# A change to a kernel

A Trainium2 kernel in raw Bass. Each change is traced through the code before it is run; then its result is given, and at the end why.

## The inputs

From the reference program:

~~~python
D_MODEL = 1024
BATCH = 1
SEQ = 256
DEPTH = 1
DEC_BATCH = 8
DEC_SEQ = 8
PAST_LEN = 2048
PAGE_SIZE = 128
MIX_WIDTH = D_MODEL
MOBA_HEADS = 8
MOBA_HEAD_DIM = 64
D_MOBA = MOBA_HEADS * MOBA_HEAD_DIM
MOBA_BLOCK = 256
MOBA_TOPK = 3
Q_BLOCK = 32
ROPE_THETA = 500000.0
ROPE_DIMS = MOBA_HEAD_DIM // 4
GLA_HEADS = 4
GLA_DK = 64
GLA_DV = 128
D_GLA_K = GLA_HEADS * GLA_DK
D_GLA = GLA_HEADS * GLA_DV
GLA_GATE_RANK = 16
GLA_GATE_NORM = 16.0
GLA_CHUNK = 64
D_FF = 2816
N_SUBLAYERS = 3
ALPHA = (2.0 * DEPTH) ** 0.25
BETA = (8.0 * DEPTH) ** -0.25
LN_EPS = 1e-5
RMS_EPS = 1e-6
MIX_COLS = (D_MOBA, D_MOBA, D_MOBA, D_GLA_K, D_GLA_K, D_GLA, D_GLA, GLA_GATE_RANK)
MIX_SPLITS = tuple(int(s) for s in np.cumsum(MIX_COLS)[:-1])
D_MIX_IN = int(sum(MIX_COLS))
kernel_name = 'hybrid_moba_gla_macaron_step'
_drawn_inputs = setup_inputs
def setup_inputs(seed: int = 0) -> dict:
    key = jax.random.key(seed)
    ks = jax.random.split(key, 21)
    n_pages = PAST_LEN // PAGE_SIZE
    n_phys = (DEC_BATCH * n_pages * 5) // 4
    def nrm(k, shape, scale):
        return jax.random.normal(k, shape, jnp.float32) * scale
    page_table = jax.random.permutation(ks[5], n_phys)[:DEC_BATCH * n_pages]
    page_table = page_table.reshape(DEC_BATCH, n_pages).astype(jnp.int32)
    return {
        'x_prompt': nrm(ks[0], (BATCH, SEQ, D_MODEL), 1.0),
        'x_sample': nrm(ks[1], (DEC_BATCH, DEC_SEQ, D_MODEL), 1.0),
        'cache_k': nrm(ks[2], (DEPTH, n_phys, PAGE_SIZE, MOBA_HEADS, MOBA_HEAD_DIM), 1.0),
        'cache_v': nrm(ks[3], (DEPTH, n_phys, PAGE_SIZE, MOBA_HEADS, MOBA_HEAD_DIM), 1.0),
        'state_gla': nrm(ks[4], (DEPTH, DEC_BATCH, GLA_HEADS, GLA_DK, GLA_DV), 1.0),
        'page_table': page_table,
        'c_prompt': nrm(ks[6], (BATCH, D_MODEL), 1.0),
        'c_sample': nrm(ks[7], (DEC_BATCH, D_MODEL), 1.0),
        'w_ada': nrm(ks[8], (DEPTH, D_MODEL, 3 * N_SUBLAYERS * D_MODEL), 0.5 * D_MODEL ** -0.5),
        'b_ada': nrm(ks[9], (DEPTH, 3 * N_SUBLAYERS * D_MODEL), 0.01),
        'ln_g': 1.0 + nrm(ks[10], (DEPTH, N_SUBLAYERS, D_MODEL), 0.01),
        'ln_b': nrm(ks[11], (DEPTH, N_SUBLAYERS, D_MODEL), 0.01),
        'w_ffn1_in': nrm(ks[12], (DEPTH, D_MODEL, 2 * D_FF), D_MODEL ** -0.5),
        'w_ffn1_out': nrm(ks[13], (DEPTH, D_FF, D_MODEL), BETA * D_FF ** -0.5),
        'w_mix_in': nrm(ks[14], (DEPTH, D_MODEL, D_MIX_IN), D_MODEL ** -0.5),
        'w_gk_up': nrm(ks[15], (DEPTH, GLA_GATE_RANK, D_GLA_K), GLA_GATE_RANK ** -0.5),
        'b_gk': nrm(ks[16], (DEPTH, D_GLA_K), 0.1),
        'gla_norm_g': 1.0 + nrm(ks[17], (DEPTH, GLA_DV), 0.01),
        'w_mix_out': nrm(ks[18], (DEPTH, MIX_WIDTH, D_MODEL), BETA * MIX_WIDTH ** -0.5),
        'w_ffn2_in': nrm(ks[19], (DEPTH, D_MODEL, 2 * D_FF), D_MODEL ** -0.5),
        'w_ffn2_out': nrm(ks[20], (DEPTH, D_FF, D_MODEL), BETA * D_FF ** -0.5),
    }
def setup_inputs(seed=0):
    import zlib
    import numpy as np
    out = dict(_drawn_inputs(seed))
    spreads = {}
    factors = {'ln_g': 3.106, 'gla_norm_g': 200.0, 'cache_v': 15.89, 'ln_b': 5.512, 'cache_k': 4.979}
    for name, (base, spread) in spreads.items():
        noise = np.random.default_rng([zlib.crc32(name.encode()), seed]).standard_normal(out[name].shape)
        drawn = base * np.exp(spread * noise) if base else spread * noise
        out[name] = __import__('jax').numpy.asarray(drawn.astype(out[name].dtype))
    for name, factor in factors.items():
        out[name] = (out[name] * factor).astype(out[name].dtype)
    return out
~~~

## The kernel

This version passes the check below. Parts that the changes do not touch are left out, as marked.

~~~python
from contextlib import ExitStack
import numpy as np
import concourse.bass as bass
from concourse import mybir
F32 = mybir.dt.float32
F32R = mybir.dt.float32r
I32 = mybir.dt.int32
ALU = mybir.AluOpType
ACT = mybir.ActivationFunctionType
X_AXIS = mybir.AxisListType.X
P = 128
D = 1024
KT = D // P
S = 256
NB, T = 8, 8
NS = NB * T
# ... lines 17 to 21 left out
HP = H // 2
GH, GK, GV = 4, 64, 128
GP = GH // 2
# ... lines 25 to 32 left out
NM = 9
NC = 1 + NB
# ... lines 35 to 53 left out
    if MO <= n < MO + 2:
        return 32
    return 32 * sum(1 for m in range(n % R, n + 1, R) if not MO <= m < MO + 2)
def is_ada(n):
# ... lines 58 to 63 stand in the diff
def wbuf(n):
    return WPOS[n] % 2
def before_refill(n):
    return WSLOTS[WPOS[n] - 2] + 1 if WPOS[n] >= 2 else 0
# ... lines 68 to 143 left out
    queue, last, buf, before = [(MI + x) % R for x in range(R)] + [IN_H], {}, [], []
# ... lines 145 to 175 left out
def v_index(i, bi, g):
    return 8 * i + 4 * bi + g
def shape_constants():
# ... lines 179 to 185 stand in the diff
    rot = np.zeros((P, P))
    for m in range(P):
        d = m % HD
# ... lines 189 to 192 left out
    parts["rot"] = rot
    half = 8
    inv = np.float32(500000.0) ** (-np.arange(half, dtype=np.float32) / np.float32(half))
    pos = np.concatenate([np.arange(S), np.tile(PAST + np.arange(T), NB)]).astype(np.float32)
    ang = (pos[None, :] * inv.astype(np.float32)[:, None]).astype(np.float32)
    cos, sin = np.ones((P, N)), np.zeros((P, N))
    for m in range(P):
        if m % HD < 16:
            cos[m], sin[m] = np.cos(ang[m % 8]), np.sin(ang[m % 8])
    parts["cos"], parts["sin"] = cos, sin
    q = p[:, None]
    c1 = np.where(np.arange(P)[None] <= q, 0.0, NEG)
    c2 = np.where(np.arange(S)[None] <= q + P, 0.0, NEG)
    parts["causal"] = np.concatenate([c1, c2], 1)
    c_, bi_, hh_, t_ = p // 32, p // 16 % 2, p // 8 % 2, p % 8
    own = np.full((P, NPAIR, NS), NEG)
# ... lines 209 to 212 left out
    parts["own"] = own.reshape(P, -1)
    f = np.arange(4 * HD)[None]
    parts["diag"] = ((f // P == bi_[:, None]) & (f // HD % 2 == hh_[:, None])).astype(float)
    f = np.arange(HP * 2 * T)[None]
    parts["sel"] = ((f // 16 == c_[:, None]) & (f // 8 % 2 == bi_[:, None]) & (f % 8 == t_[:, None])).astype(float)
    tie = (np.arange(NBLK)[None, :] < np.arange(NBLK)[:, None]).astype(float)
    parts["tie"] = np.broadcast_to(tie.reshape(1, -1), (P, NBLK * NBLK))
    reset = np.ones((P, N))
    reset[:, [0] + [S + T * b for b in range(NB)]] = 0.0
    parts["reset"] = reset
# ... lines 223 to 226 left out
    parts["gmask"] = np.stack(masks, 1).reshape(P, -1).astype(float)
    parts["bmask"] = (np.arange(NB)[None] == q // T).astype(float)
    at, out = {}, []
    w = 0
    for name, a in parts.items():
        at[name] = (w, w + a.shape[1])
# ... lines 233 to 235 left out
CAT, CTAB = shape_constants()
# ... lines 237 to 243 left out
NPRM = _r
def layer_kernel(nc, a, o):
    ctx = ExitStack()
    with ctx:
        def sb(name, shape, dt=F32, where=ctx):
            return where.enter_context(nc.sbuf_tensor(name, shape, dt))
        def sem(name):
            return ctx.enter_context(nc.semaphore(name))
        cst = sb("cst", [P, CTAB.shape[1]])
        def C(name, rows=P):
            lo, hi = CAT[name]
            return cst[0:rows, lo:hi]
# ... lines 256 to 262 left out
        PT = sb("PT", [P, NPAGE, P])
        X = sb("X", [P, KT, N])
        Z = sb("Z", [P, KT, N])
# ... lines 266 to 270 left out
        mod = sb("mod", [P, NM * KT, NC])
        cpk = sb("cpk", [P, KT, 32])
        arow = sb("arow", [P, 2, 256])
        affine = sb("affine", [P, KT, NC])
        prmT = sb("prmT", [P, NPRM])
# ... lines 276 to 302 left out
        B = [ctx.enter_context(nc.psum_tensor(f"B{i}", [P, 512], F32)) for i in range(8)]
# ... lines 304 to 322 left out
        def page_at(b, j):
            if b == IN_H:
                half = (pages_h, pages_l)[j // 2][:, HP:KT, :].rearrange("p c n -> p (c n)")
# ... lines 326 to 358 left out
        prob_own, PT_own, om = arow[:, 0, 0:P], arow[:, 0, P:2 * P], arow[:, 1, :]
# ... lines 360 to 365 left out
        own_mask = C("own").rearrange("p (i s) -> p i s", i=NPAIR)
        tie_mask = C("tie").rearrange("p (n m) -> p n m", n=NBLK)
        gmask = C("gmask").rearrange("p (l i) -> p l i", l=5)
        landed = [sem(f"landed_{i}") for i in range(R)]
        landed_mo = [sem(f"landed_mo_{i}") for i in range(2)]
        page_landed = [sem(f"page_landed_{i}") for i in range(GROUPS + 3)]
        hi_ready, lo_ready = sem("hi_ready"), sem("lo_ready")
        used = sem("used")
        s_c, s_prm, s_x, s_cst = sem("c_landed"), sem("prm_landed"), sem("x_landed"), sem("cst_landed")
        s_early = sem("early_cst_landed")
        s_gla, s_pg = sem("gla_landed"), sem("pages_landed")
        act_step, dve_step, pool_step = sem("act_step"), sem("dve_step"), sem("pool_step")
# ... lines 378 to 384 stand in the diff
        mean_ready, d_ready, sq_ready, sq_used = sem("mean_ready"), sem("d_ready"), sem("sq_ready"), sem("sq_used")
        std_ready = sem("std_ready")
        rg_hi, rg_lo, mi_sig = sem("rg_hi"), sem("rg_lo"), sem("mi_sig")
        roped, mod_ready = sem("roped"), sem("mod_ready")
        new_ready = sem("new_ready")
        ps_max, ps_exp, ps_norm, po_hi = sem("ps_max"), sem("ps_exp"), sem("ps_norm"), sem("po_hi")
        g_abs, g_ln, g_D, g_e, g_qk = sem("g_abs"), sem("g_ln"), sem("g_D"), sem("g_e"), sem("g_qk")
        g_eb, kd_diff, g_kd, kd_ready, att_ready = (sem("g_eb"), sem("kd_diff"), sem("g_kd"), sem("kd_ready"),
                                                    sem("att_ready"))
        go_sq, go_r, go_o, go_hi, go_done = sem("go_sq"), sem("go_r"), sem("go_o"), sem("go_hi"), sem("go_done")
        x_scaled, x_final, rows_zero = sem("x_scaled"), sem("x_final"), sem("rows_zero")
        sp_half, km_ready = sem("sp_half"), sem("km_ready")
        q_zero, q_ready, pad_zero = sem("q_zero"), sem("q_ready"), sem("pad_zero")
        tp_filled, tp_act, tp_dve = sem("tp_filled"), sem("tp_act"), sem("tp_dve")
        s_out, own_ready, bias_ready, exp_done = sem("s_out"), sem("own_ready"), sem("bias_ready"), sem("exp_done")
        rinv_ready, v_used, pv_out, om_ready = sem("rinv_ready"), sem("v_used"), sem("pv_out"), sem("om_ready")
        late_copied, mo_whole = sem("late_copied"), sem("mo_whole")
        o_hi, s_act, s_dve = sem("o_hi"), sem("s_act"), sem("s_dve")
        y_T, y_act, y_dve, y_stored, stored = sem("y_T"), sem("y_act"), sem("y_dve"), sem("y_stored"), sem("stored")
        MEAN, VAR = B[7][:, 0:N], B[3][:, 0:N]
        Y_BANKS = [B[4], B[5], B[6], B[0], B[1], B[2]]
        Y_GROUPS = [(half, t) for half in range(2) for t in range(3)]
# ... lines 407 to 425 left out
        def _(sp):
# ... lines 427 to 449 left out
            def load_wide(t, src, c):
# ... lines 451 to 453 left out
                for ks in (slice(0, 4), slice(4, 8)):
                    sp.dma_start(dst[:, ks, :], src[:, ks, bass.ds(c, 256)]).then_inc(landing(t.n0), 16)
            def load_ada(n):
                turn, half = divmod(ADA_AT[n], 2)
                pair = PAIR_AT[turn]
# ... lines 459 to 464 left out
            def load_ffn_in(t, src, c):
# ... lines 466 to 468 left out
                for h in range(2):
                    sp.dma_start(dst[:, h, :, :], src[:, :, h, bass.ds(c, P)]).then_inc(landed[t.n0 % R], 16)
# ... lines 471 to 553 left out
        def _(pe):
            ident = C("ident")
# ... lines 556 to 598 left out
            def early_slot(k):
                t = At(MO + k)
                vh, vl = split_view(wh, t.n0, "wide"), split_view(wl, t.n0, "wide")
                parts = [(c, 0, N) for c in range(HP, KT)] + [(c, 0, S) for c in range(HP)]
                wait_high(t)
                for h in range(2):
                    for c, lo, hi in parts:
                        out, w = B[MO_BANKS[k] + h][:, lo:hi], vh[:, c, h * P:(h + 1) * P]
                        pe.matmul(out, w, Hh[:, c, lo:hi], start=(c == HP), stop=False)
                        pe.matmul(out, w, Hl[:, c, lo:hi], start=False, stop=False)
                wait_low(t)
                for h in range(2):
                    for c, lo, hi in parts:
                        pe.matmul(B[MO_BANKS[k] + h][:, lo:hi], vl[:, c, h * P:(h + 1) * P], Hh[:, c, lo:hi],
# ... lines 613 to 622 left out
            def turn_late(k):
                pe.wait_ge(late_copied, k + 1)
                for h in range(2):
                    m = pe.matmul(B[MO_BANKS[k] + h][:, S:N], arow[0:NS, k, h * P:(h + 1) * P], ident[0:NS, 0:NS],
                                  start=False, stop=True)
                m.then_inc(mo_whole, 1)
            def hidden_slot(t, half, bank):
                vh, vl = split_view(wh, t.n0, "ffn_out"), split_view(wl, t.n0, "ffn_out")
                wait_high(t)
                ks = range(11 * half, 11 * half + 11)
                product(B[bank][:, 0:N], t, [vh[:, k, :] for k in range(11)], [vl[:, k, :] for k in range(11)],
                        [Gh[:, k, :] for k in ks], [Gl[:, k, :] for k in ks],
                        half == 0, half == 1, False).then_inc(used, 1)
# ... lines 636 to 654 stand in the diff
                    for j in range(4):
                        if j % 2 == 0:
                            pe.wait_ge(out_read, i * 2 + (read + j // 2 - 1))
                        hidden_slot(At(base + j, i, 4), j % 2, j // 2)
            def keep_busy(bank, n):
                for _ in range(n):
                    pe.matmul(bank[:, :], ident, cst[:, 0:512], start=True, stop=True)
            def norm_mean(s):
# ... lines 663 to 665 left out
                pe.matmul(MEAN, C("mean"), zsum[:, :], start=True, stop=False)
                pe.wait_ge(z_ready, KT * s + KT - 1)
                pe.matmul(MEAN, C("mean"), Z[:, KT - 2, :], start=False, stop=False)
                pe.wait_ge(z_ready, KT * s + KT)
                pe.matmul(MEAN, C("mean"), Z[:, KT - 1, :], start=False, stop=True).then_inc(mean_ready, 1)
            def norm_var(s):
                for j in range(4):
                    pe.wait_ge(sq_ready, 4 * s + j + 1)
                    for k in range(2):
                        m = pe.matmul(VAR, C("mean"), sq[:, j % 2, k, :], start=(j == 0 and k == 0),
                                      stop=(j == 3 and k == 1))
                    m.then_inc(sq_used, 1)
            def x_tile(k):
# ... lines 679 to 682 left out
                for t, (t0, tn) in enumerate(TILES):
                    m = pe.transpose(B[(2 + k) % 4][:, t0:t0 + tn], xn[0:tn, t, k * P:(k + 1) * P],
                                     ident[0:tn, 0:tn])
# ... lines 686 to 688 left out
            for k in range(KT):
                m = pe.transpose(B[0][:, NC * k:NC * (k + 1)], crow[:, k * P:(k + 1) * P], ident[0:NC, 0:NC])
            m.then_inc(c_T, 1)
            pe.wait_ge(c_ready, 1)
            for k in range(8):
                ada_slot(A1 + k)
                if k == 4:
                    pe.wait_ge(s_prm, 16 * len(PRM_ROWS))
                    pe.transpose(B[1][:, 0:NPRM], prow[:, :], ident[0:NPRM, 0:NPRM]).then_inc(prm_T, 1)
                    pe.wait_ge(s_x, 32)
                if k >= 4:
# ... lines 700 to 710 stand in the diff
                    pe.wait_ge(out_read, i * 2 + (READ["F1"] + j - 1))
                    if i == 0 and j == 0:
                        first_slot(At(F1), "ffn_in", 0, 0)
                    else:
# ... lines 715 to 722 stand in the diff
                ada_slot(A2 + k)
                if k == 1:
                    norm_mean(0)
# ... lines 726 to 733 stand in the diff
                n, m = FILL_AT[key], BEFORE[FILL_AT[key]]
                if m is not None:
                    if on_act(FILLS[m]):
# ... lines 737 to 748 left out
            def turn_keys(i, j, bi):
                at = wait_pages(("k", i, j, bi))
                for p in range(4):
                    bank = turn_bank(("k", i, j, bi, p))
                    for c in range(HP):
                        m = pe.transpose(bank[:, c * P:(c + 1) * P], at[p][:, c * P:(c + 1) * P], ident)
# ... lines 755 to 765 left out
            def own_scores(i):
                bank = turn_bank(("own", i))
                for bi in range(2):
                    for c in range(HP):
                        m = pe.matmul(bank[32 * c:32 * c + 32, 0:NS], Qz[:, 2 * i + bi, c, :], knew[:, c, :],
                                      start=(bi == 0), stop=(bi == 1))
                m.then_inc(tp_filled, 1)
            def turn_probs(i):
                for q in range(5):
                    bank = turn_bank(("p", i, q))
                    pe.wait_ge(exp_done, 9 * i + min(2 * q + 2, 9))
                    if q < 4:
                        for p in range(4):
                            at = (4 * q + p) * P
                            m = pe.transpose(bank[:, p * P:(p + 1) * P], prob[:, at:at + P], ident)
                    else:
                        m = pe.transpose(bank[:, 0:P], prob_own, ident)
                    m.then_inc(tp_filled, 1)
            def values(i, bi, g):
                out = B[OB][:, bi * P:(bi + 1) * P]
                at = wait_pages(("v", i, g, bi))
# ... lines 787 to 804 left out
            def pick_heads(i):
                bank = turn_bank(("pick", i))
# ... lines 807 to 811 left out
            def prompt_scores(h):
                bank = turn_bank(("ps", h))
# ... lines 814 to 816 left out
                pe.matmul(bank[:, P:3 * P], q[:, P:S], k_[:, 0:S], start=True, stop=True).then_inc(tp_filled, 1)
            def turn_prompt(h):
                bank = turn_bank(("pt", h))
# ... lines 820 to 823 left out
            def prompt_values(c):
                bank = turn_bank(("po", c))
# ... lines 826 to 833 left out
            def level(lv):
# ... lines 835 to 837 left out
                for t in tiles:
                    t0 = TILES[t][0]
                    i0 = t0 if lv < 5 else P
                    for h in range(GH):
                        rows = slice(GK * (h % 2), GK * (h % 2) + GK)
                        at = 256 * t + h // 2 * P
# ... lines 844 to 874 left out
            def group_mean(h):
                bank = turn_bank(("gm", h))
                pe.wait_ge(go_sq, h + 1)
                pe.matmul(bank[:, 0:N], C("gmean"), gsq[h], start=True, stop=True).then_inc(tp_filled, 1)
            def turn_kd():
                bank = turn_bank(("kd", 0))
                pe.wait_ge(kd_ready, 1)
                for t in range(2):
                    for c in range(GP):
                        m = pe.transpose(bank[:, 256 * t + c * P:256 * t + (c + 1) * P],
                                         tK[:, c, t * P:(t + 1) * P], ident)
                m.then_inc(tp_filled, 1)
                bank = turn_bank(("kd", 1))
                for c in range(GP):
                    m = pe.transpose(bank[0:NS, c * P:(c + 1) * P], tK[:, c, S:N], ident)
                m.then_inc(tp_filled, 1)
            def state_prompt():
                bank = turn_bank(("sp",))
                wait_act(("kd", 0))
                for c in range(GP):
                    cs = slice(c * 256, (c + 1) * 256)
                    for t in range(2):
                        m = pe.matmul(bank[:, cs], kdn[:, t, c * P:(c + 1) * P], vgn[:, t, cs], start=(t == 0),
                                      stop=(t == 1))
                m.then_inc(tp_filled, 1)
            def state_sample(b):
                bank = turn_bank(("ss", b))
                pe.wait_ge(km_ready, b + 1)
                for c in range(GP):
                    cs = slice(c * 256, (c + 1) * 256)
                    m = pe.matmul(bank[:, cs], kdm[:, b % 2, c * P:(c + 1) * P], vgn[0:NS, 2, cs],
                                  start=True, stop=True)
                m.then_inc(tp_filled, 1)
            def mix(k):
# ... lines 909 to 926 left out
                if k == 15:
                    state_prompt()
                if 16 <= k <= 19:
# ... lines 930 to 935 stand in the diff
                for k in range(KT):
                    pe.matmul(rg[0:RANK, 0:N], wrgh[:, k, :], Hh[:, k, :], start=(k == 0), stop=False)
                    pe.matmul(rg[0:RANK, 0:N], wrgh[:, k, :], Hl[:, k, :], start=False, stop=False)
                    m = pe.matmul(rg[0:RANK, 0:N], wrgl[:, k, :], Hh[:, k, :], start=False, stop=(k == KT - 1))
# ... lines 940 to 946 stand in the diff
            def rotate(c):
                pe.wait_ge(out_read, READ["MI"] + c // 2 + 1)
                pe.matmul(turn_bank(("rot", c))[:, 0:N], C("rot"), M[:, c, :], start=True, stop=True
                          ).then_inc(tp_filled, 1)
            def turn_back(name, base):
                for t, (t0, tn) in enumerate(TILES):
                    bank = turn_bank((name, t))
                    for x in range(4):
                        m = pe.transpose(bank[0:tn, x * P:(x + 1) * P], M[:, base + x, t0:t0 + tn], ident)
# ... lines 956 to 1080 left out
            keep_busy(B[2], 6)
            for n, (half, t) in enumerate(Y_GROUPS):
                t0, tn = TILES[t]
                for k in range(4 * half, 4 * half + 4):
                    if t == 0:
                        pe.wait_ge(x_final, k + 1)
                    m = pe.transpose(Y_BANKS[n][0:tn, (k % 4) * P:(k % 4 + 1) * P], X[:, k, t0:t0 + tn], ident)
                m.then_inc(y_T, 1)
        @block.scalar
        def _(act):
            step = Steps(act, act_step)
            def act_(out, in_, func=ACT.Copy, **kw):
                return act.activation(out, in_, func, **kw)
# ... lines 1094 to 1099 left out
            def round_input(s, lo=0, hi=KT):
                src = scaled if s else Z
                act.wait_ge(hs_ready, s + 1 + (1 if s or lo else 0))
                act_(Hh[:, lo:hi, S:N], src[:, lo:hi, S:N]).then_inc(hh_ready, 1)
                for k in range(lo, hi):
                    act.wait_ge(h_ready, KT * s + k + 1)
                    if s:
                        act_(Hh[:, k, 0:S], src[:, k, 0:S], ACT.Identity, bias=mod[:, 3 * s * KT + k, 0:1]
                             ).then_inc(hh_ready, 1)
                    else:
                        act_(Hh[:, k, 0:S], src[:, k, 0:S]).then_inc(hh_ready, 1)
# ... lines 1111 to 1116 left out
            def norm_root(s):
                act.wait_ge(sq_used, 4 * s + 4)
                act_(rstd[:, :], VAR, ACT.Sqrt, bias=C("eps")).then_inc(std_ready, 1)
            act.dma_start(crow[0:1, :], a["c_prompt"]).then_inc(s_c, 16)
            act.dma_start(crow[1:NC, :], a["c_sample"]).then_inc(s_c, 16)
# ... lines 1122 to 1124 left out
            act.wait_ge(c_T, 1)
            act.wait_ge(c_zero, 1)
            act_(cpk[:, :, 0:NC], B[0][:, 0:NC * KT].rearrange("p (k c) -> p k c", k=KT)).then_inc(c_ready, 1)
            def ada_rows(pair, last):
# ... lines 1129 to 1135 stand in the diff
                if k == 4:
                    ada_rows(2, A1 + 5)
                act.wait_ge(x_T, k + 1)
                act_(X[:, k, :], B[(2 + k) % 4][:, 0:N]).then_inc(x_copied, 1)
# ... lines 1140 to 1219 left out
            def level_exps(lv):
                act.wait_ge(g_D, lv + 1)
                ns = N if lv == 0 else S
                act_(tE[:, :, 0:ns], (tD if lv == 0 else tE)[:, :, 0:ns], ACT.Exp, scale=1 / 16).then_inc(act_step, 1)
# ... lines 1224 to 1226 left out
                act_(tD[:, :, 0:ns], tD[:, :, 0:ns], ACT.Exp, scale=-1 / 16).then_inc(g_e, 1)
            def mix(k):
# ... lines 1229 to 1236 left out
                if k == 4:
                    act_(eb, bb[:, :, S:N], ACT.Exp, scale=1 / 16).then_inc(g_eb, 1)
                if k == 13:
                    act.wait_ge(kd_diff, 1)
                    act_(tE[:, :, :], tD[:, :, :], ACT.Exp, scale=-1 / 16).then_inc(g_kd, 1)
# ... lines 1242 to 1251 left out
                if k == 15:
                    wait_fill(("sp",))
                    src = tb(("sp",)).rearrange("p (c h v) -> p c h v", c=GP, h=2)
                    act_(stp[0:GK, :, :], src[0:GK, :, 0, :]).then_inc(sp_half, 1)
                    act_(stp[GK:P, :, :], src[GK:P, :, 1, :]).then_inc(tp_act, 1)
                if k == 16:
                    act.wait_ge(tp_dve, dve_through(FILL_AT[("gm", GH - 1)]))
                    step(act_(gv, gv, ACT.Ln))
                    act_(gv, gv, ACT.Exp, scale=-0.5).then_inc(go_r, 1)
# ... lines 1261 to 1270 left out
            for n in range(12):
# ... lines 1272 to 1284 left out
                if n == 1:
                    act.wait_ge(g_abs, 1)
                    step(act_(tK[:, :, :], tE[:, :, :], ACT.Exp, scale=-1.0))
                    act_(tQ[:, :, :], tK[:, :, :], ACT.Ln, bias=1.0).then_inc(g_ln, 1)
# ... lines 1289 to 1398 left out
            for k in range(KT):
                act.wait_ge(x_scaled, k + 1)
                b = PRM_AT["ln_b"] + 2 * KT + k
                act_(X[:, k, :], X[:, k, :], ACT.Identity, bias=prmT[:, b:b + 1]).then_inc(x_final, 1)
            for n in Y_ON_ACT:
                half, t = Y_GROUPS[n]
                tn = TILES[t][1]
                act.wait_ge(y_T, n + 1)
                act_(xn[0:tn, t, 512 * half:512 * (half + 1)], Y_BANKS[n][0:tn, :]).then_inc(y_act, 1)
        @block.vector
        def _(dve):
# ... lines 1410 to 1412 left out
            def low(t):
                n = t.n0
                dve.wait_ge(hi_ready, t(split_through))
                if before_refill(n):
                    dve.wait_ge(used, before_refill(n))
# ... lines 1418 to 1427 stand in the diff
            def gate_vec(m, w):
                v = mod[:, m * KT:(m + 1) * KT, :]
                step(dve.tensor_scalar(v, v, 1.0, w, ALU.add, ALU.mult))
            def samples(m):
                return mod[:, m * KT:(m + 1) * KT, 1:NC].unsqueeze(3).broadcast_to([P, KT, NB, T])
            def fuse_affine(s):
                sc, sh = mod[:, (3 * s + 1) * KT:(3 * s + 2) * KT, :], mod[:, 3 * s * KT:(3 * s + 1) * KT, :]
                lo = (s - 1) * KT
                g, b = [prmT[:, PRM_AT[name] + lo:PRM_AT[name] + lo + KT].unsqueeze(2).broadcast_to([P, KT, NC])
                        for name in ("ln_g", "ln_b")]
                step(dve.tensor_tensor(affine[:, :, :], sc, b, ALU.mult))
                step(dve.tensor_tensor(sh, sh, affine[:, :, :], ALU.add))
                step(dve.tensor_tensor(sc, sc, g, ALU.mult))
            def modulate(s, lo=0, hi=KT):
                dst = scaled if s else Z
                ds = dst[:, lo:hi, S:N].rearrange("p k (b t) -> p k b t", b=NB)
                src = (Z if s else X)[:, lo:hi, S:N]
                if s:
                    r = rstd[:, S:N].unsqueeze(1).broadcast_to([P, KT, NS])
                    step(dve.tensor_tensor(dst[:, :, S:N], src, r, ALU.mult))
                    src = dst[:, :, S:N]
                step(dve.tensor_tensor(ds, src.rearrange("p k (b t) -> p k b t", b=NB), samples(3 * s + 1)[:, lo:hi],
                                       ALU.mult))
                dve.tensor_tensor(ds, ds, samples(3 * s)[:, lo:hi], ALU.add).then_inc(hs_ready, 1)
                def prompt(k):
                    sc = mod[:, (3 * s + 1) * KT + k, 0:1]
# ... lines 1454 to 1456 left out
                    else:
                        m = dve.tensor_scalar(dst[:, k, 0:S], X[:, k, 0:S], sc, mod[:, k, 0:1], ALU.mult, ALU.add)
                    m.then_inc(h_ready, 1)
                def rest(k):
                    dve.wait_ge(hh_ready, rounded(s, k))
                    hh = f32(Hh[:, k, 0:S])
                    if s:
                        m = dve.scalar_tensor_tensor(out=Hl[:, k, 0:S], in0=dst[:, k, 0:S],
                                                     scalar=mod[:, 3 * s * KT + k, 0:1], in1=hh, op0=ALU.add,
# ... lines 1466 to 1469 left out
                prompt(lo)
                prompt(lo + 1)
                dve.wait_ge(hs_ready, s + 1 + (1 if s or lo else 0))
                dve.wait_ge(hh_ready, rounded(s, lo) - 1)
                dve.tensor_tensor(Hl[:, lo:hi, S:N], dst[:, lo:hi, S:N], f32(Hh[:, lo:hi, S:N]), ALU.subtract
                                  ).then_inc(hl_ready, 1)
                for k in range(lo, hi):
                    dve.wait_ge(h_ready, KT * s + k + 1)
                    rest(k)
                    if k + 2 < hi:
                        prompt(k + 2)
            def stream(s, k):
                g, b = PRM_AT["ln_g"] + s * KT + k, PRM_AT["ln_b"] + s * KT + k
                step(dve.scalar_tensor_tensor(out=X[:, k, :], in0=Z[:, k, :], scalar=prmT[:, g:g + 1], in1=rstd[:, :],
                                              op0=ALU.mult, op1=ALU.mult))
                step(dve.tensor_scalar(X[:, k, :], X[:, k, :], prmT[:, b:b + 1], None, ALU.add))
            def residual(k, bank, g, last, done):
                one = lambda v: v.rearrange("p o n -> p (o n)")
                if isinstance(k, int):
                    zk, xk = Z[:, k, :], X[:, k, :]
                    gp, gs = mod[:, g * KT + k, 0:1], mod[:, g * KT + k, 1:NC]
                else:
                    zk, xk = one(Z[:, bass.ds(k, 1), :]), one(X[:, bass.ds(k, 1), :])
                    gp = one(mod[:, bass.ds(k + g * KT, 1), 0:1])
                    gs = one(mod[:, bass.ds(k + g * KT, 1), 1:NC])
                step(dve.tensor_scalar(zk[:, 0:S], bank[:, 0:S], gp, None, ALU.mult))
                m = dve.tensor_tensor(zk[:, S:N].rearrange("p (b t) -> p b t", b=NB),
                                      bank[:, S:N].rearrange("p (b t) -> p b t", b=NB),
                                      gs.unsqueeze(2).broadcast_to([P, NB, T]), ALU.mult)
# ... lines 1499 to 1503 left out
                dve.scalar_tensor_tensor(out=zk, in0=xk, scalar=ALPHA, in1=zk, op0=ALU.mult, op1=ALU.add
                                         ).then_inc(z_ready, 1)
            def norm(s, between=lambda: None):
                two = lambda v: v.unsqueeze(1).broadcast_to([P, 2, N])
# ... lines 1508 to 1515 left out
            def hidden(k, j, read):
# ... lines 1517 to 1521 left out
                else:
                    gh, gl = [v[:, bass.ds(k, 1), :].rearrange("p o n -> p (o n)") for v in (Gh, Gl)]
                step(dve.tensor_copy(gh, hf[:, j, :]))
                dve.tensor_tensor(gl, hf[:, j, :], f32(gh), ALU.subtract).then_inc(g_ready, 1)
            dve.wait_ge(c_sig, 1)
            dve.tensor_tensor(crow[:, :], crow[:, :], csig[:, :], ALU.mult).then_inc(c_silu, 1)
            dve.wait_ge(prm_T, 1)
# ... lines 1529 to 1550 stand in the diff
            fuse_affine(1)
            dve.wait_ge(s_gla, 32)
            dve.wait_ge(rg_hi, 1)
            dve.tensor_tensor(wrgl[:, :, :], wrg[:, :, :], f32(wrgh[:, :, :]), ALU.subtract).then_inc(rg_lo, 1)
# ... lines 1555 to 1558 left out
                        residual(i * 2 + j // 2, B[j // 2], 2, True, i * 2 + (READ["O1"] + j // 2 + 1))
                    if 4 * i + j < 14:
                        low(At(O1 + j + 2, i, 4))
            norm(0)
# ... lines 1563 to 1570 stand in the diff
            fuse_affine(2)
            def wait_fill(key):
                dve.wait_ge(tp_filled, FILL_AT[key] + 1)
            def wait_act(key):
# ... lines 1575 to 1584 left out
            def block_values(i, j):
                dve.wait_ge(s_out, 2 * (4 * i + j) + 2)
                src = B[j % 2][:, :].rearrange("p (n k) -> p n k", n=2)
                dve.tensor_reduce(gate[:, 2 * j:2 * j + 2], src, X_AXIS, ALU.add).then_inc(dve_step, 1)
                step.k += 1
                dve.tensor_reduce(bmax[:, 2 * j:2 * j + 2], src, X_AXIS, ALU.max).then_inc(s_dve, 1)
            def own(i):
# ... lines 1592 to 1594 left out
                dve.tensor_tensor(dst, tb(("own", i))[:, 0:NS], own_mask[:, i, :], ALU.add).then_inc(tp_dve, 1)
                dve.wait_ge(tp_dve, dve_through(n))
                dve.tensor_reduce(bmax[:, NBLK:NBLK + 1], dst, X_AXIS, ALU.max).then_inc(own_ready, 1)
            def choose(i):
# ... lines 1599 to 1601 left out
                gm = gate.unsqueeze(1).broadcast_to([P, NBLK, NBLK])
                gn = gate.unsqueeze(2).broadcast_to([P, NBLK, NBLK])
# ... lines 1604 to 1606 left out
                step(dve.tensor_tensor(wins, wins, ties, ALU.add))
                step(dve.tensor_reduce(rank, wins, X_AXIS, ALU.add))
                step(dve.tensor_scalar(rank, rank, TOPK - 0.5, NEG, ALU.is_gt, ALU.mult))
                step(dve.tensor_tensor(bmax[:, 0:NBLK], bmax[:, 0:NBLK], rank, ALU.add))
                step(dve.tensor_reduce(mneg, bmax, X_AXIS, ALU.max))
# ... lines 1612 to 1614 left out
                dve.tensor_scalar(nbias[:, 0:NBLK], rank, nbias[:, NBLK:NBLK + 1], None, ALU.add
# ... lines 1616 to 1621 left out
            def probs_dve(i, q):
# ... lines 1623 to 1625 left out
                if q < 4:
                    dst, src = PT[:, 4 * q:4 * q + 4, :], tb(("p", i, q)).rearrange("p (k s) -> p k s", k=4)
                else:
                    dst, src = PT_own, tb(("p", i, q))[:, 0:P]
                dve.tensor_copy(dst, src).then_inc(tp_dve, 1)
# ... lines 1631 to 1642 left out
            def prompt_max(h):
# ... lines 1644 to 1648 left out
                dve.tensor_tensor(pr, tb(("ps", h))[:, 0:3 * P], C("causal"), ALU.add).then_inc(tp_dve, 1)
                dve.wait_ge(tp_dve, dve_through(n))
                dve.tensor_reduce(m_[:, 0:1], pr[:, 0:P], X_AXIS, ALU.max).then_inc(dve_step, 1)
# ... lines 1652 to 1691 left out
            def level_masks(lv):
                mk = gmask[:, lv, :].unsqueeze(1).unsqueeze(1).broadcast_to([P, 2, GP, P])
                dst = att[:, 0:2, :, :]
                for odd in range(2):
                    n = FILL_AT[("ga", lv, odd)]
                    wait_fill(("ga", lv, odd))
                    src = tb(("ga", lv, odd)).rearrange("p (t h i) -> p t h i", t=2, h=GP)
                    to = (masked if lv else dst).rearrange("p t (h two) i -> p two t h i", two=2)[:, odd]
                    dve.tensor_tensor(to, src, mk, ALU.mult).then_inc(tp_dve, 1)
                    dve.wait_ge(tp_dve, dve_through(n))
                if lv == 0:
                    mk = gmask[0:NS, 0, 0:NS].unsqueeze(1).broadcast_to([NS, GP, NS])
                    for odd in range(2):
                        wait_fill(("ga2", odd))
                        src = tb(("ga2", odd))[0:NS, 0:2 * P].rearrange("p (h i) -> p h i", h=GP)[:, :, 0:NS]
                        to = att[0:NS, 2, :, 0:NS].rearrange("p (h two) i -> p two h i", two=2)[:, odd]
                        dve.tensor_tensor(to, src, mk, ALU.mult).then_inc(tp_dve, 1)
                    dve.wait_ge(tp_dve, dve_through(FILL_AT[("ga2", 1)]))
                    dve.sem_inc(att_ready, 1)
                else:
                    dve.tensor_tensor(dst, dst, masked, ALU.add).then_inc(att_ready, 1)
# ... lines 1713 to 1730 left out
            def state_new(b):
                wait_fill(("ss", b))
                src = tb(("ss", b)).rearrange("p (c h v) -> p c h v", c=GP, h=2)
# ... lines 1734 to 1740 left out
            def mix(k):
# ... lines 1742 to 1749 left out
                if k == 12:
# ... lines 1751 to 1757 left out
                    dve.tensor_tensor(tD[:, :, S:N].rearrange("p c (b t) -> p c b t", b=NB), bs,
                                      bs[:, :, :, T - 1:T].broadcast_to([P, 2, NB, T]), ALU.subtract).then_inc(kd_diff, 1)
# ... lines 1760 to 1796 left out
            def rope(c):
                wait_fill(("rot", c))
                dve.tensor_tensor(hf[:, 1, :], tb(("rot", c))[:, 0:N], C("sin"), ALU.mult).then_inc(tp_dve, 1)
                step(dve.tensor_tensor(M[:, c, :], M[:, c, :], C("cos"), ALU.mult))
                dve.wait_ge(tp_dve, dve_through(FILL_AT[("rot", c)]))
                dve.tensor_tensor(M[:, c, :], M[:, c, :], hf[:, 1, :], ALU.add).then_inc(roped, 1)
# ... lines 1803 to 1911 left out
            for k in range(2):
                dve.wait_ge(used, MO + k + 1)
                dve.tensor_copy(arow[0:NS, k, :], late_out(k)).then_inc(late_copied, 1)
# ... lines 1915 to 1956 left out
            for n, (half, t) in enumerate(Y_GROUPS):
                if n not in Y_ON_ACT:
                    tn = TILES[t][1]
                    dve.wait_ge(y_T, n + 1)
                    dve.tensor_copy(xn[0:tn, t, 512 * half:512 * (half + 1)], Y_BANKS[n][0:tn, :]).then_inc(y_dve, 1)
        @block.gpsimd
        def _(pool):
            step = Steps(pool, pool_step)
            pool.memset(cpk[:, :, :], 0.0).then_inc(c_zero, 1)
# ... lines 1966 to 1987 left out
            pool.wait_ge(ada_comb, 18)
# ... lines 1989 to 2034 left out
~~~

## The check

Each version is built for the chip and then run in the instruction-level simulator with its race detector on. The run must end, and the outputs must be finite and agree with the reference within bounds. A version can fail by a data race, a semaphore race, a deadlock, NaN or inf, wrong values, a read of memory that it has not written, or a refusal by the build. The simulator fills memory that was never written with NaN and refuses most reads of bytes that still belong to an earlier tile.

## Change 1, to the kernel above

~~~diff
--- before.py
+++ after.py
@@ -58,6 +58,9 @@
     return n < F1 or (F1 <= n < O1 and (n - F1) % 2 == 1) or A2 <= n < MI
 ADA_AT = {n: m for m, n in enumerate([n for n in range(END) if is_ada(n)])}
 PAIR_AT = [0, 2, 1, 3] + list(range(4, 18))
+ADA_PAIRS = len(PAIR_AT)
+def ada_bank(pair):
+    return 6 if pair == ADA_PAIRS - 1 else 4 + pair % 2
 WSLOTS = [n for n in range(END) if not is_ada(n)]
 WPOS = {n: i for i, n in enumerate(WSLOTS)}
 PARTS = [0 if is_ada(n) else 1 for n in range(END)]
@@ -179,7 +182,6 @@
     p = np.arange(P)
     parts = {}
     parts["ident"] = np.eye(P)
-    parts["comb"] = (np.arange(NC)[None] == p[:, None] % 32).astype(float)
     parts["mean"] = np.full((P, P), 1.0 / D)
     parts["gmean"] = np.full((P, P), 1.0 / GV)
     parts["eps"] = np.full((P, 1), LN_EPS)
@@ -378,7 +380,7 @@
         c_sig, c_silu, c_T, c_ready, c_zero = sem("c_sig"), sem("c_silu"), sem("c_T"), sem("c_ready"), sem("c_zero")
         prm_T, x_T, x_copied = sem("prm_T"), sem("x_T"), sem("x_copied")
         out_read = sem("out_read")
-        ada_row, ada_comb = sem("ada_row"), sem("ada_comb")
+        ada_row, ada_comb, ada_sum = sem("ada_row"), sem("ada_comb"), sem("ada_sum")
         hs_ready, h_ready, hh_ready, hl_ready = sem("hs_ready"), sem("h_ready"), sem("hh_ready"), sem("hl_ready")
         sig_ready, g_ready = sem("sig_ready"), sem("g_ready")
         z_ready, zsum_ready = sem("z_ready"), sem("zsum_ready")
@@ -636,19 +638,18 @@
             def ada_slot(n):
                 pair, half = divmod(ADA_AT[n], 2)
                 v = raw[:, n % R, :].rearrange("p (k f) -> p k f", k=4)
-                if half == 0 and pair >= 2:
-                    pe.wait_ge(ada_row, pair - 1)
+                if half == 0 and 2 <= pair < ADA_PAIRS - 1:
+                    pe.wait_ge(ada_sum, pair - 1)
                 pe.wait_ge(landed[n % R], landed_need(n))
                 for k in range(4):
-                    m = pe.matmul(B[4 + pair % 2][32 * k:32 * k + 32, :], cpk[:, 4 * half + k, :], v[:, k, :],
+                    m = pe.matmul(B[ada_bank(pair)][32 * k:32 * k + 32, :], cpk[:, 4 * half + k, :], v[:, k, :],
                                   start=(half == 0), stop=(half == 1))
                 m.then_inc(used, 1)
-            def ada_turn(pair, bank, tile):
+            def ada_turn(pair):
                 pe.wait_ge(ada_row, pair + 1)
                 for h in range(4):
-                    col = NC * (tile + h)
-                    m = pe.matmul(B[bank][:, col:col + NC], arow[:, h // 2, h % 2 * P:(h % 2 + 1) * P],
-                                  C("comb"), start=True, stop=True)
+                    m = pe.transpose(B[ada_bank(pair)][:, h * P:(h + 1) * P],
+                                     arow[:, h // 2, h % 2 * P:(h % 2 + 1) * P], ident)
                 m.then_inc(ada_comb, 1)
             def hidden_out(base, read):
                 for i in range(4):
@@ -700,11 +701,11 @@
                     x_tile(2 * (k - 4))
                     x_tile(2 * (k - 4) + 1)
                 if k in (2, 4, 6):
-                    ada_turn(k // 2 - 1, 7 if k == 6 else 6, 4 * PAIR_AT[k // 2 - 1])
+                    ada_turn(k // 2 - 1)
                 if k < 4:
                     keep_busy(B[0], 2)
-            ada_turn(3, 7, 4 * PAIR_AT[3])
-            keep_busy(B[4], 2)
+            ada_turn(3)
+            keep_busy(B[6], 2)
             pe.wait_ge(x_copied, KT)
             for i in range(11):
                 for j in range(2):
@@ -715,8 +716,8 @@
                         pair_slot(At(F1 + 4 * i + 2 * j), "ffn_in", 2 * j)
                     ada_slot(F1 + 4 * i + 2 * j + 1)
                     if i >= 1 and j == 0:
-                        ada_turn(3 + i, 7, 4 * (i - 1))
-            ada_turn(14, 7, 40)
+                        ada_turn(3 + i)
+            ada_turn(14)
             pe.wait_ge(g_ready, FC)
             hidden_out(O1, READ["O1"])
             for k in range(6):
@@ -726,8 +727,8 @@
                 if k == 2:
                     norm_var(0)
                 if k in (2, 4):
-                    ada_turn(15 + k // 2 - 1, 6, 16 + 2 * k - 4)
-            ada_turn(17, 6, 24)
+                    ada_turn(15 + k // 2 - 1)
+            ada_turn(17)
             keep_busy(B[2], 3)
             pe.wait_ge(out_read, READ["MI"])
             def turn_bank(key):
@@ -930,6 +931,7 @@
                     state_sample(2 * (k - 16))
                     state_sample(2 * (k - 16) + 1)
             def gates():
+                pe.wait_ge(mod_ready, 1)
                 pe.wait_ge(rg_hi, 1)
                 pe.wait_ge(rg_lo, 1)
                 rg = turn_bank(("rg",))
@@ -940,7 +942,6 @@
                 m.then_inc(tp_filled, 1)
             def gates_up():
                 wait_act(("rg",))
-                pe.wait_ge(mod_ready, 1)
                 for c in range(GP):
                     pe.matmul(turn_bank(("z", c))[:, 0:N], wgk[:, c * P:(c + 1) * P], hf[0:RANK, 0, :], start=True,
                               stop=True).then_inc(tp_filled, 1)
@@ -1129,7 +1130,7 @@
                 act.wait_ge(used, last + 1)
                 if pair >= 1:
                     act.wait_ge(ada_comb, pair)
-                act_(arow[:, :, :].rearrange("p a f -> p (a f)"), B[4 + pair % 2][:, :]).then_inc(ada_row, 1)
+                act_(arow[:, :, :].rearrange("p a f -> p (a f)"), B[ada_bank(pair)][:, :]).then_inc(ada_row, 1)
             ada_rows(0, A1 + 1)
             ada_rows(1, A1 + 3)
             for k in range(KT):
@@ -1418,10 +1419,15 @@
                 dst = low_mo if n == MO + 1 else wl[:, wbuf(n), :]
                 dve.tensor_tensor(dst, raw_view(n), f32(wh[:, wbuf(n), :]), ALU.subtract
                                   ).then_inc(lo_ready, 1)
-            def add_bias(bank, col, lo, hi):
-                src = B[bank][:, col:col + NC * (hi - lo)].rearrange("p (m c) -> p m c", c=NC)
-                bias = prmT[:, lo:hi].unsqueeze(2).broadcast_to([P, hi - lo, NC])
-                step(dve.tensor_tensor(mod[:, lo:hi, :], src, bias, ALU.add))
+            def strip_sum(pair):
+                dve.wait_ge(ada_comb, pair + 1)
+                src = B[ada_bank(pair)][:, :].rearrange("p (h s c) -> p h c s", h=4, s=4)[:, :, 0:NC, :]
+                at = 4 * PAIR_AT[pair]
+                dve.tensor_reduce(mod[:, at:at + 4, :], src, X_AXIS, ALU.add).then_inc(ada_sum, 1)
+            def bias_of(lo, hi):
+                return prmT[:, lo:hi].unsqueeze(2).broadcast_to([P, hi - lo, NC])
+            def add_bias(lo, hi):
+                step(dve.tensor_tensor(mod[:, lo:hi, :], mod[:, lo:hi, :], bias_of(lo, hi), ALU.add))
             def scale_vec(m):
                 v = mod[:, m * KT:(m + 1) * KT, :]
                 step(dve.tensor_scalar(v, v, 1.0, None, ALU.add))
@@ -1529,22 +1535,27 @@
             dve.tensor_copy(prmT[:, :], B[1][:, 0:NPRM]).then_inc(out_read, 1)
             dve.wait_ge(out_read, 1)
             for lo, hi in ((0, KT // 2), (KT // 2, KT)):
-                dve.wait_ge(ada_comb, 4 if lo else 2)
-                add_bias(7 if lo else 6, NC * lo, lo, hi)
-                add_bias(7 if lo else 6, NC * (KT + lo), KT + lo, KT + hi)
+                strip_sum(2 if lo else 0)
+                strip_sum(3 if lo else 1)
+                dve.wait_ge(ada_sum, 4 if lo else 2)
                 scale = mod[:, KT + lo:KT + hi, :]
-                step(dve.tensor_scalar(scale, scale, 1.0, None, ALU.add))
+                step(dve.scalar_tensor_tensor(out=scale, in0=scale, scalar=1.0, in1=bias_of(KT + lo, KT + hi),
+                                              op0=ALU.add, op1=ALU.add))
+                add_bias(lo, hi)
                 dve.wait_ge(x_copied, hi)
                 modulate(0, lo, hi)
             low(At(F1))
             low(At(F1 + 2))
             for i in range(11):
                 for j in range(2):
+                    if i >= 1 and j == 1:
+                        strip_sum(3 + i)
                     dve.wait_ge(sig_ready, i * 2 + (j + 1))
                     hidden(i * 2 + j, j, i * 2 + (READ["F1"] + j + 1))
                     low(At(F1 + 2 * j + 4 if 2 * i + j < 20 else O1 + j, i if 2 * i + j < 20 else 0, 4))
-            dve.wait_ge(ada_comb, 15)
-            add_bias(7, 0, 2 * KT, 60)
+            strip_sum(14)
+            dve.wait_ge(ada_sum, 15)
+            add_bias(2 * KT, 60)
             gate_vec(2, 0.5)
             scale_vec(4)
             gate_vec(5, 1.0)
@@ -1563,8 +1574,10 @@
             modulate(1)
             low(At(MI))
             low(At(MI + 1))
-            dve.wait_ge(ada_comb, 18)
-            add_bias(6, 16 * NC, 60, 72)
+            for pair in range(15, ADA_PAIRS):
+                strip_sum(pair)
+            dve.wait_ge(ada_sum, ADA_PAIRS)
+            add_bias(60, 72)
             dve.sem_inc(mod_ready, 1)
             scale_vec(7)
             gate_vec(8, 0.5)
~~~

### Trace

1. Hunks in order.
- Constants: `ADA_PAIRS = 18` (4 + 14 entries of `PAIR_AT`). `ada_bank(pair)` gives bank 6 for pair 17, otherwise 4 or 5.
- `shape_constants`: part `comb` goes, so later columns of `cst` shift.
- Semaphores: `ada_sum` is added.
- `ada_slot`: its reuse wait moves from `ada_row` to `ada_sum`, pairs 2 to 16. `ada_turn`: four transposes into the pair's own bank replace matmuls against `comb` into banks 6 and 7.
- A1 loop: `ada_turn` calls lose bank and column; `keep_busy` moves from B[4] to B[6].
- F1 loop and A2 loop: the same call changes, up to `ada_turn(17)`.
- `gates`/`gates_up`: the `mod_ready` wait moves earlier on PE.
- ScalarE `ada_rows`: reads `B[ada_bank(pair)]`.
- VectorE: `strip_sum` reduces four strips into `mod` and increments `ada_sum`; `add_bias` works in place.
- VectorE start, F1 loop, after F1, and before `mod_ready`: calls of `strip_sum`, and waits on `ada_sum` at 2, 4, 15 and 18.

2. Numbers of the slots. `is_ada(n)` is true for all n < F1, and the PE loop issues `ada_slot(A1 + k)` for k = 0 to 7. `ada_rows(0, A1 + 1)`, `ada_rows(1, A1 + 3)` and `ada_rows(2, A1 + 5)` fix two slots a pair: A1+0,1 are pair 0; A1+2,3 pair 1; A1+4,5 pair 2; A1+6,7 pair 3. The F1 loop has 22 ada slots, pairs 4 to 14. The A2 loop has 6, pairs 15 to 17. This sums to 18, as `PAIR_AT` has.

3. Is the strip layout summed properly? `ada_slot` writes strip k at partitions 32k to 32k+31 from `cpk[:, 4 * half + k, :]`, 32 columns wide. ScalarE copies 128 x 512 to `arow`. Transpose h puts partition 32s + c into column h*128 + 32s + c. The view `(h s c)` with h=4, s=4 leaves c=32, is permuted to `p h c s` and cut to c < 9. The reduction over X sums s, giving [P, 4, 9], which is the shape of `mod[:, at:at + 4, :]`. Formula closed. Each transpose is 128 x 128 and four fill exactly one 2 KiB bank. Both inputs are fp32; the VectorE reads one PSUM operand and writes SBUF, which the Trainium skill's PSUM page allows.

4. First trips on PE. k=0, 1: pair 0 is below 2, no wait on `ada_sum`; B[4] is filled. k=2: `ada_slot(A1 + 2)` writes the first half of pair 1's sum into B[5], then `ada_turn(0)` waits `ada_row` >= 1. ScalarE gives this after `used` >= A1+2 through `ada_rows(0, A1 + 1)`. The transposes overwrite B[4] after ScalarE's read completed, since `ada_row` is incremented by that copy. `ada_comb` becomes 1. k=3: second half of pair 1. ScalarE's `ada_rows(1, A1 + 3)` needs `ada_comb` >= 1, which is met, so `ada_row` becomes 2. No race here.

5. Trip k=4. PE calls `ada_slot(A1 + 4)`: pair 2, half 0. The condition `half == 0 and 2 <= pair < ADA_PAIRS - 1` holds, so PE runs `pe.wait_ge(ada_sum, 1)`. Who raises `ada_sum` to 1? The only increment is in `strip_sum`, on the VectorE, and its first call is `strip_sum(2 if lo else 0)` with lo = 0.

6. What must the VectorE pass before that call? Its stream reads `dve.tensor_tensor(crow[:, :], ...).then_inc(c_silu, 1)`, then `dve.wait_ge(prm_T, 1)`, then `dve.tensor_copy(prmT[:, :], B[1][:, 0:NPRM]).then_inc(out_read, 1)`, then `dve.wait_ge(out_read, 1)`, then the loop with `strip_sum(0)`. So `prm_T` >= 1 is needed first. Who raises `prm_T`? PE does: `pe.transpose(B[1][:, 0:NPRM], prow[:, :], ...).then_inc(prm_T, 1)`, under `if k == 4:`. That line stands after `ada_slot(A1 + k)` in the same trip.

7. Is there an escape? PE's queue is in order for waits: the sequencer does not go on to the transpose while the `ada_sum` wait is unmet. TensorE's reorder window only pulls LDWEIGHTS ahead; the skill's TensorE page says MATMULs keep program order, and a transpose is one. Since `prm_T` starts at 0, the VectorE stops at `prm_T` >= 1. The cycle is PE waiting for `ada_sum` = 1, VectorE waiting for `prm_T` = 1, and PE holding the only printed source of `prm_T` behind its own wait. Before the change the k=4 slot waited `ada_row` >= 1, which ScalarE supplied without VectorE's `prm_T`. That wait closed; the new one does not. ScalarE next stops at `used` >= A1+6, for `ada_rows(2, A1 + 5)`, which never comes.

8. Later places, briefly. F1: pair 4 needs `ada_sum` >= 3, from `strip_sum(2)`, issued before the F1 work. Pair 6, at i=2, needs 5, from `strip_sum(4)` at VectorE i=1, j=1, whose `ada_turn(4)` is issued at PE i=1, j=0. At i=10 pair 14 needs 13, from `strip_sum(12)` in trip i=9. These would close. A2: pair 15 needs 14 and pair 16 needs 15, from `strip_sum(13)` and `strip_sum(14)`, both issued before O1's residuals.

9. Pair 17 goes to B[6] with no wait, since pair 15's sum in B[5] comes only after `modulate(1)`. Its transposes wait for `ada_row` >= 18, which follows ScalarE's read. `mod_ready` in `gates` now stands before the first mixing bank reuse there; whether every earlier `turn_bank` use of banks 4 to 6 is covered lies in lines left out, and this is not decided.

10. Biases. For scale the loop gives (x + 1) + bias, and for shift x + bias, with `mod` slots 0-3, 8-11, then 4-7, 12-15 matching `PAIR_AT` [0, 2, 1, 3]. `dve.wait_ge(ada_sum, 4 if lo else 2)` orders the reduction before the use. Columns 16 to 59 come from pairs 4 to 14, and 60 to 71 from 15 to 17. Values would be right.

11. Does anything fail before the stall? The build sees legal shapes: `scalar_tensor_tensor` with a broadcast `in1` of [P, 4, 9] agrees with its output. Steps 4 and 5 show no unordered access in PE trips 0 to 3. The seen lines name `comb` nowhere after the change; unseen lines are not judged.

12. Weighing. One fault is certain on every schedule and comes at the fifth ada slot: PE waits for a sum that the VectorE can make only after a transpose placed later on PE. The remaining doubts sit later and are not reached. The forecast is a deadlock.

Verdict before the run: it deadlocks (chance of passing: 3 in 100).

### Result

The version deadlocked.

~~~text
DeadlockException: Deadlock detected!
simulate(): machine quiescent with 13 timeline(s) still parked — deadlock:
  Core 0: DVE waits for PE, PE waits for DVE.
  Core 0: DVE is stuck at I-10234 (TensorCopy, kernel.py:1535): prm_T (Sem131) is 0 and must be >= 1. PE I-2432 (Matmult, kernel.py:698) would add 1, but comes 5 instructions after I-2426, where PE is stuck.
  Core 0: PE is stuck at I-2426 (EventSemaphore, just before kernel.py:645): ada_sum (Sem137) is 0 and must be >= 1. DVE I-10237 (TensorReduce, kernel.py:1426) would add 1, but comes 2 instructions after I-10234, where DVE is stuck; 17 more instructions would add to it.
  Core 0: PL is stuck at I-12125 (TensorCopy, kernel.py:1989): z_ready (Sem144) is 0 and must be >= 1. DVE I-10594 (TensorScalarPtr, kernel.py:1510) would add 1, but comes 202 instructions after I-10234, where DVE is stuck; 23 more instructio
~~~

## Trying a fix

Steps 5 to 7 found this fault. PE, stuck at I-2426, is `ada_slot`'s wait for `ada_sum` >= 1. DVE, stuck at I-10234, is the `prmT` copy needing `prm_T`, which PE's I-2432 would raise. The PL entry, cut short, only follows from DVE's stall.

~~~diff
--- before.py
+++ after.py
@@ -1532,9 +1532,11 @@
             dve.wait_ge(c_sig, 1)
             dve.tensor_tensor(crow[:, :], crow[:, :], csig[:, :], ALU.mult).then_inc(c_silu, 1)
+            strip_sum(0)
             dve.wait_ge(prm_T, 1)
             dve.tensor_copy(prmT[:, :], B[1][:, 0:NPRM]).then_inc(out_read, 1)
             dve.wait_ge(out_read, 1)
             for lo, hi in ((0, KT // 2), (KT // 2, KT)):
-                strip_sum(2 if lo else 0)
+                if lo:
+                    strip_sum(2)
                 strip_sum(3 if lo else 1)
                 dve.wait_ge(ada_sum, 4 if lo else 2)
~~~

`strip_sum(0)` needs only `ada_comb` >= 1, given at k=2 without `prm_T`, so the k=4 slot passes and `prm_T` follows. The k=6 slot needs `strip_sum(1)`, fed by `ada_turn(1)` at k=4. The sums keep their order and total 18. The remaining risk is hidden later: bank reuse in left-out mixing lines, or constants shifted by the removal of `comb`. The printed counts close, so a pass is likelier. Chance of passing: 80 in 100.

The patched version passed the check.

The run confirms that the early `strip_sum(0)` breaks the cycle and that no later wait or read fails the check; the patched version was not run on a chip. It cures the fault and keeps the whole change. The `prmT` copy now stands behind the first sum on DVE. Raising `prm_T` above the fifth slot on PE would also break the cycle, but would put that slot behind the `s_prm` wait. The remark on left-out mixing lines was a stated risk, not part of the cause.

## Why change 1 failed

The rule, from the code, is that a wait holds everything later on its engine's queue, so a producer must be able to reach its increment without anything that stands behind the consumer's wait. Before the change, `ada_row` protected these lines, since ScalarE's first copy raised it without `prm_T`. A chip would hang as well: the Trainium skill's page on debugging hangs lists unsatisfiable semaphore waits as a cause.

The trace in hindsight. The forecast of a deadlock was right. Steps 5 and 6 decided it, and they hold.

Step 7 is false in one side remark: "ScalarE next stops at `used` >= A1+6". The call `ada_rows(2, A1 + 5)` stands under `if k == 4`, and the trip `k == 0` comes before it with `act.wait_ge(x_T, k + 1)`. The `x_tile` calls stand on PE behind the blocked slot, so ScalarE likely stops at `x_T` >= 1; the increment itself is in left-out lines. The cycle does not depend on this.

Step 9's doubt about `turn_bank` reuse of banks 4 to 6 rests on left-out lines. The patched version keeps the `mod_ready` placement and passed, so the simulator raised no objection there.

To carry over. When a change makes one engine's wait depend on an increment from another engine, list every wait before that increment on the producer's queue. Check that none needs, directly or through a further engine, an increment that stands behind the waiting engine's wait.
